# A change to a kernel

A Trainium2 kernel in raw Bass. Each change is traced through the code before it is run; then its result is given, and at the end why.

## The inputs

From the reference program:

~~~python
D_MODEL = 1024
BATCH = 1
SEQ = 1024
DEPTH = 1
HEAD_DIM = 64
SWA_Q_HEADS = 8
SWA_KV_HEADS = 2
SWA_GROUP = SWA_Q_HEADS // SWA_KV_HEADS
WINDOW = 128
FOX_HEADS = 4
MLA_HEADS = 4
MLA_Q_RANK = 256
MLA_KV_RANK = 128
MLA_NOPE_DIM = 64
MLA_ROPE_DIM = 32
MLA_V_DIM = 64
ROPE_THETA = 10000.0
REL_BUCKETS = 32
REL_MAX_DIST = 128
D_FF = 2816
CONV_WIDTH = 3
Q_BLOCK = 128
EPS = 1e-6
NEG_INF = -1e30
SWA_WIDTH = SWA_Q_HEADS * HEAD_DIM
FOX_WIDTH = FOX_HEADS * HEAD_DIM
MLA_WIDTH = MLA_HEADS * MLA_V_DIM
MIX_WIDTH = SWA_WIDTH + FOX_WIDTH + MLA_WIDTH
SWA_COLS = (SWA_Q_HEADS + 2 * SWA_KV_HEADS) * HEAD_DIM
FOX_COLS = 3 * FOX_HEADS * HEAD_DIM + FOX_HEADS
MLA_COLS = MLA_Q_RANK + MLA_KV_RANK + MLA_ROPE_DIM
IN_COLS = SWA_COLS + FOX_COLS + MLA_COLS
MLA_QK_DIM = MLA_NOPE_DIM + MLA_ROPE_DIM
GRID_W = 64
CTX_LEN = 256
N_HEADS = 8
N_KV_HEADS = 2
GQA_GROUP = N_HEADS // N_KV_HEADS
ATT_WIDTH = N_HEADS * HEAD_DIM
KV_WIDTH = N_KV_HEADS * HEAD_DIM
CONV_GROUPS = 8
def setup_inputs(seed=0):
    out = dict(first_inputs(seed))
    for name, value in second_inputs(seed + 1).items():
        if name != "x":
            out[name + "_2"] = value
    return out
def setup_inputs(seed=0):
    import zlib
    import numpy as np
    out = dict(_drawn_inputs(seed))
    spreads = {}
    factors = {'swa_sinks': 7.949,
     'conv_b': 3.275,
     'ctx_2': 6.707,
     'c_ctx_2': 3.308,
     'b_ada_2': 7.706,
     'sink_2': 8.0,
     'g_ffn_2': 5.123}
    for name, (base, spread) in spreads.items():
        noise = np.random.default_rng([zlib.crc32(name.encode()), seed]).standard_normal(out[name].shape)
        drawn = base * np.exp(spread * noise) if base else spread * noise
        out[name] = __import__('jax').numpy.asarray(drawn.astype(out[name].dtype))
    for name, factor in factors.items():
        out[name] = (out[name] * factor).astype(out[name].dtype)
    return out
~~~

## The kernel

This version passes the check below. Parts that the changes do not touch are left out, as marked.

~~~python
import math
from contextlib import ExitStack
import numpy as np
import concourse.bass as bass
from concourse import mybir
F32 = mybir.dt.float32
F32R = mybir.dt.float32r
BF16 = mybir.dt.bfloat16
U32 = mybir.dt.uint32
ALU = mybir.AluOpType
ACT = mybir.ActivationFunctionType
AX_X = mybir.AxisListType.X
P = 128
S = 1024
D = 1024
KT = D // P
NT = S // P
HALF = 512
# ... lines 19 to 25 left out
FT = FF // P
CTX = 256
NE = 16
# ... lines 29 to 31 left out
ROW = D + NE
ADA = 3 * D // 2
ITEM = 2048
COLS = {}
# ... lines 36 to 48 left out
def bass_two_blocks(nc, T):
    with ExitStack() as ctx:
        def sem(name):
            return ctx.enter_context(nc.semaphore(name))
# ... lines 53 to 68 left out
        o_hi, c_hi, o_lo, c_lo = split_views(("o_hi", 48, [4, S]), ("c_hi", 80, [4, S]), ("o_lo", 128, [4, S]), ("c_lo", 176, [4, S]))
# ... lines 70 to 73 left out
        cols = ctx.enter_context(nc.sbuf_tensor("cols", [P, NCOLS], F32))
        const = ctx.enter_context(nc.sbuf_tensor("const", [P, NCONST], F32))
        tiny = ctx.enter_context(nc.sbuf_tensor("tiny", [P, 480], F32))
        maskbf = ctx.enter_context(nc.sbuf_tensor("maskbf", [P, 3, P], BF16))
        ps = ctx.enter_context(nc.psum_tensor("ps", [P, 8, 512], F32))
        def view(kb, n):
            at = int(kb * 256)
            a = int(kb >= 96)
            return arena[a][:, at - a * 96 * 256:at - a * 96 * 256 + n]
        def view3(kb, a, b):
            return view(kb, a * b).rearrange("p (a b) -> p a b", a=a)
# ... lines 85 to 87 left out
            return const[:, CONST[name][0]:CONST[name][0] + CONST[name][1]]
        def bank(b, n=512):
            return ps[:, b, 0:n]
# ... lines 91 to 97 stand in the diff
        xT = view3(96, KT, S)
        wv = view3(64, KT, 384)
        VH = view3(128, NT, 512)
        swaq = view3(144, 4, S)
        swak = view(160, S)
        swav = view3(164, NT, 128)
        swab = view3(168, SWA_H, 256)
        mflip = view3(184, SWA_H, 256)
        sq = [view(176, S), view(180, S)]
        ssq = view(184, S)
        rstdB = view(188, S)
        probs = [view(176, S), view(180, S)]
        probsT = [view(184, S), view(188, S)]
        cq = view3(176, 2, S)
# ... lines 112 to 127 left out
        late_probs = [view(64, S), view(68, S)]
        band = view(152, 320).bitcast(BF16)
        band_last = view(153.25, 256).bitcast(BF16)
        late_probsT = [view(72, S), view(76, S)]
# ... lines 132 to 141 left out
        ctxT, hcT = view3(80, KT, CTX), view3(168, KT, CTX)
        ctx_sq, ctx_ssq, ctx_rstd = [view(88, CTX), view(89, CTX)], view(93, CTX), view(94, CTX)
        q2 = view3(128, 4, S)
        k2 = view(144, S)
        v2 = view3(148, NT, 128)
        vT = view(152, S)
        kc = view(164, CTX)
        vc = view3(165, 2, 128)
        rope2 = view3(156, 2, S)
# ... lines 151 to 173 stand in the diff
        mod = tiny[:, 128:208].rearrange("p (a b) -> p a b", b=2)
        scT = tiny[:, 208:224].rearrange("p (k b) -> p k b", b=2)
        gsc = tiny[:, 224:248].rearrange("p (a b) -> p a b", b=8)
        sinkB = tiny[:, 248:264].rearrange("p (a b) -> p a b", b=8)
        epst = tiny[:, 264:265]
# ... lines 179 to 181 left out
        vpad = tiny[:, 282:286]
# ... lines 183 to 186 left out
        rsum = tiny[:, 344:352]
        rmx = tiny[:, 352:360]
# ... lines 189 to 200 left out
        gpad = tiny[:, 417:418]
# ... lines 202 to 207 left out
        ident = con("ident")
        identb, causalb, leftb = maskbf[:, 0, :], maskbf[:, 1, :], maskbf[:, 2, :]
        ext_d = nc.dram_tensor("bias_line", (8, 384), F32, kind="Internal")
        h_d = nc.dram_tensor("routed_rows", (S, ROW), F32, kind="Internal").ap()
        acc_d = nc.dram_tensor("residual_rows", (S, D), F32, kind="Internal").ap()
        par = sem("params_loaded")
        xld = sem("x_loaded")
        wl = [sem(f"slot{s}_loaded") for s in range(12)]
# ... lines 216 to 222 left out
        s_sq = sem("square_done")
        s_add = sem("square_added")
        s_ssq = sem("squares_summed")
# ... lines 226 to 233 stand in the diff
        s_rs = sem("inverse_root_ready")
        s_h = sem("normalised")
        s_hb = sem("shifted")
        s_zn = sem("branch_scaled")
        s_x = sem("residual_added")
        tps = sem("tile_half_computed")
        evv = sem("tile_evacuated_dve")
        eva = sem("tile_evacuated_act")
# ... lines 242 to 272 left out
        s_wl = [sem("stream_slot0_loaded"), sem("stream_slot1_loaded")]
        s_whi = sem("weight_high_ready")
        s_wlo = sem("weight_low_ready")
# ... lines 276 to 286 left out
        s_act = sem("gated")
# ... lines 288 to 295 left out
        s_cx = sem("context_proj")
        s_cxe = sem("context_evacuated")
        s_rp = sem("rope2_loaded")
# ... lines 299 to 305 stand in the diff
        s_lg = sem("logits_done")
        s_rm = sem("logits_shifted")
        s_re = sem("router_exp")
        s_aff = sem("affinity_done")
        s_tkst = [sem("rows_stored0"), sem("rows_stored1")]
# ... lines 311 to 316 left out
        s_g2 = sem("gate2_computed")
        s_g2e = sem("gate2_ready")
# ... lines 319 to 332 left out
        s_lr = sem("last_rows_added")
        s_ls = sem("last_rows_stored")
        s_out = sem("stored")
# ... lines 336 to 346 stand in the diff
            def mark(self, ins):
                ins.then_inc(self.s, 1)
                self.k += 1
            def need(self):
                self.eng.wait_ge(self.s, self.base + self.k)
            def link(self, ins):
                self.mark(ins)
                self.need()
# ... lines 355 to 360 left out
        PH = ["w_in", "gate2", "expert"]
        USE = {"w_in": [4, 3, 0, 0], "gate2": [1, 1, 1, 1], "expert": [NE] * 12}
        def loads_before(ph, s):
# ... lines 364 to 370 stand in the diff
        def in2_used(i):
            return tps, 2 * T_IA + i + 1 if i < 12 else 2 * (T_CV + i - 12) + 2
        def parts_used(ph, half, g, q):
# ... lines 374 to 379 stand in the diff
            turn = [(1, e), (2, e)] if last else [(1, e), (0, e + 1), (2, e)]
            return [(j * KT + k, 4 * n + k // 2, k % 2, ee) for j, (n, ee) in enumerate(turn) for k in range(KT)]
        @block.sync
        def _(sp):
            sp.dma_start(cols[:], T["cols"]).then_inc(par, 16)
            sp.dma_start(const[:], T["const"]).then_inc(par, 16)
            sp.dma_start(fbias[0:4], T["forget_bias"].rearrange("a (h o) -> (a h) o", o=1)).then_inc(par, 16)
            sp.dma_start(sinkB[:, 0, :], T["swa_sinks"].to_broadcast([P, 8])).then_inc(par, 16)
            sp.dma_start(sinkB[:, 1, :], T["sink_2"].to_broadcast([P, 8])).then_inc(par, 16)
            sp.dma_start(relb, T["rel_bias"]).then_inc(par, 16)
            sp.dma_start(onehot, T["onehot"]).then_inc(par, 16)
            sp.dma_start(extm, T["extmask"]).then_inc(par, 16)
            for i in range(4):
                sp.dma_start(xT[:, 2 * i:2 * i + 2, :], T["xT"][:, 2 * i:2 * i + 2, :]).then_inc(xl[i], 16)
            ada = T["w_ada_2"].rearrange("l (k p) n -> (l k) p n", p=P)
            for k in range(6):
                sp.dma_start(adaA[k], ada[k, :, 0:2 * D]).then_inc(s_al[k], 16)
            sp.dma_start(wv, T["w_in_v"]).then_inc(extra, 16)
            for i in range(7):
                if i == 2:
# ... lines 400 to 405 left out
                    sp.wait_ge(s_h, KT)
# ... lines 407 to 445 left out
            for half in range(2):
# ... lines 447 to 451 left out
                for g in range(FT // 2):
                    sp.wait_ge(s_wlo, 2 * (G_DN[half] + g) - 2)
                    sp.dma_start(slot[(G_DN[half] + g) % 2], down[:, g, :]).then_inc(s_wl[(G_DN[half] + g) % 2], 16)
                    if half:
                        if g == 3:
                            sp.wait_ge(s_act, 2 * FT + 1)
                            sp.dma_start(ctxT, T["ctxT"]).then_inc(s_cl, 16)
# ... lines 459 to 466 left out
            in2 = T["w_in2"].rearrange("p (g n) -> p g n", n=ITEM)
            for g, src in enumerate(IN2):
                sp.wait_ge(s_wlo, 2 * (G_IN2 + g) - 2)
                if g == 5:
                    sp.wait_ge(s_cx, 2)
                sp.dma_start(slot[g % 2], in2[:, src, :]).then_inc(s_wl[g % 2], 16)
                if g == 0:
# ... lines 474 to 496 stand in the diff
                    if used is not None:
                        sp.wait_ge(s_elo, used + (2 * j + 2))
                    src = wx[n][e, j] if isinstance(e, int) else wx[n][bass.ds(e, 1), j].rearrange("o p a n -> p (o a) n")
                    sp.dma_start(slot[4 * n + j].rearrange("p (a n) -> p a n", a=2), src).then_inc(wl[4 * n + j], 16)
# ... lines 501 to 503 left out
            with sp.Fori(0, NE - 2) as e:
# ... lines 505 to 512 left out
            for i in range(NT):
                sp.dma_start(fin[i], acc_d[i * P:(i + 1) * P, :]).then_inc(s_fl[i], 16)
            for i in range(NT):
                sp.wait_ge(s_fo, i + 1)
                sp.dma_start(T["out"][0, i * P:(i + 1) * P, :], fin[i]).then_inc(s_out, 16)
# ... lines 518 to 520 left out
        def _(pe):
# ... lines 522 to 524 left out
            def mean(i):
                pe.wait_ge(s_ssq, i + 1)
                for t in range(NORM_N[i] // P):
                    m = pe.matmul(ps[:, NORM_PS[i], t:t + 1], NORM_AT[i][1][:, t * P:(t + 1) * P], con("mean")[:, 0:1], start=True, stop=True)
                m.then_inc(s_stat, 1)
            def spread(i):
                pe.wait_ge(s_dg, i + 1)
                for t in range(NORM_N[i] // P):
                    m = pe.matmul(ps[:, NORM_PS[i] + t // 4, (t % 4) * P:(t % 4 + 1) * P], con("mean"), NORM_AT[i][0][0][:, t * P:(t + 1) * P], start=True, stop=True)
                m.then_inc(s_bc, 1)
            def stat(i):
                mean(i)
                spread(i)
            def tile_free(t, h):
                if not isinstance(t, int) or t >= 2:
                    pe.wait_ge(evv if h == 0 else eva, t - 1)
# ... lines 541 to 619 left out
            for t in range(13):
                w = P if t < 12 else QK
                pe.wait_ge(s_ilo, 1 + t + 1)
                for h in range(2):
                    tile_free(T_IN + t, h)
                    out, hs = ps[0:w, 2 * ((T_IN + t) % 2) + h, :], slice(h * HALF, (h + 1) * HALF)
                    for k in range(KT):
                        part = slice(k * w, (k + 1) * w)
# ... lines 628 to 715 left out
            def passes(out, q, t, hi, lo, start, stop):
                w = slice(t * P, (t + 1) * P)
                pe.matmul(out, w_hi[:, q, w], hi, start=start, stop=False)
                pe.matmul(out, w_hi[:, q, w], lo, start=False, stop=False)
                return pe.matmul(out, w_lo[:, q, w], hi, start=False, stop=stop)
            def output_part(i, between={}):
# ... lines 722 to 724 left out
                for k in range(KT):
                    if k in between:
                        between[k]()
                    ks = slice(k * HALF, (k + 1) * HALF)
# ... lines 729 to 802 left out
            def input_part(t, h, i, half, between={}):
                pe.wait_ge(s_wlo, 2 * G_IN2 + i + 1)
                hi, lo = ((h_hi, h_lo), (p_hi, p_lo))[half]
# ... lines 806 to 853 left out
            def att(n, lo, hi, it, par):
# ... lines 855 to 869 left out
                return scores, lambda u: nl + CTX, values
            def units2(g, now, before=None):
                units(g, now, before, late_probs, late_probsT)
            units2(U_ATT2, att(0, 0, 1, 0, 0))
            units2(U_ATT2 + 8, att(1, -1, 1, 1, 1), att(0, 0, 1, 0, 0))
            with pe.Fori(1, NT // 2 - 1) as m:
# ... lines 876 to 882 left out
            for k in range(4):
                turn(T_AT + k, lambda h, j: att2[:, 4 * h + j, k * P:(k + 1) * P], 4)
# ... lines 885 to 924 stand in the diff
                for c in range(2):
                    m = pe.matmul(ps[:, 2 + c, :], silu_b[:, k, :], slot[k // 2][:, (k % 2) * D + c * 512:(k % 2) * D + (c + 1) * 512],
                                  start=(k == 0), stop=(k == KT - 1))
            m.then_inc(s_g2, 1)
            pe.wait_ge(s_pos, 1)
            for e in range(NE):
                if e >= 2:
                    pe.wait_ge(s_cnt, e - 1)
                for c in range(2):
                    b = 4 + 2 * (e % 2) + c
                    m = pe.matmul(ps[:, b, :], identb[0:NE, e:e + 1].to_broadcast([NE, P]), posbf[:, c * 512:(c + 1) * 512], start=True, stop=True)
                m.then_inc(s_pb, 1)
            pe.wait_ge(s_cnt, NE)
            pe.wait_ge(s_g2e, 1)
            def item(n, k, hi, lo, bank):
# ... lines 940 to 983 left out
        def _(act_e):
            ac = Chain(act_e, ach)
            sqn = [0, 0]
            def squares(i, src, ready, between={}):
                sqs, sm, _ = NORM_AT[i]
                n = NORM_N[i]
                for k in range(NORM_K[i]):
                    if k in between:
                        between[k]()
                    for w in (ready(k) or ()):
                        act_e.wait_ge(*w)
                    if k >= 3:
                        act_e.wait_ge(s_add, sqn[1] + k - 2)
                    act_e.activation(sm[:, 0:n] if k == 0 else sqs[k % 2][:, 0:n], src(k), ACT.Square).then_inc(s_sq, 1)
                sqn[1] += NORM_K[i] - 1
            def root(i):
                act_e.wait_ge(s_stat, i + 1)
                nt = NORM_N[i] // P
                act_e.activation(rms[i % 2][:, 0:nt], ps[:, NORM_PS[i], 0:nt], ACT.Sqrt, bias=epst, scale=KT / NORM_K[i]).then_inc(s_rt, 1)
            def spread(i):
                act_e.wait_ge(s_bc, i + 1)
                act_e.activation(NORM_AT[i][2][:, 0:NORM_N[i]], banks(NORM_PS[i], NORM_N[i]), ACT.Copy).then_inc(s_rs, 1)
            def norm(i):
                root(i)
                spread(i)
# ... lines 1009 to 1032 left out
            def b1(t):
                return 2 * (t % 2) + 1
            hi = slice(HALF, S)
# ... lines 1036 to 1039 left out
            for t in range(13):
# ... lines 1041 to 1046 left out
                elif t < 7:
                    dst, h = (QH, 2 * (t - 3)) if t < 5 else (KH, 2 * (t - 5))
# ... lines 1049 to 1113 left out
            def weight_high(gg, c, q, free):
                act_e.wait_ge(s_wl[c], 8 * gg + (16 - 8 * c))
                act_e.wait_ge(*free)
                act_e.activation(w_hi[:, q, :], slot[c][:, q * D:(q + 1) * D], ACT.Copy).then_inc(s_whi, 1)
# ... lines 1118 to 1163 left out
            for half in range(2):
                p0 = half * FT
                sl = G_UP[half] % 2
                def conv(j, bs=(0, 1)):
                    for b in bs:
# ... lines 1169 to 1172 left out
                        for q in range(2):
                            t = 2 * j + (q * FT + b)
                            act_e.activation(convy[b][q], ps[:, 2 * b + q, :], ACT.Identity, bias=cols[:, bass.ds(t + COLS["conv_b"][0], 1)],
                                             scale=cols[:, bass.ds(t + (COLS["conv_w"][0] + 2 * 2 * FT), 1)]).then_inc(s_ua, 1)
# ... lines 1177 to 1225 left out
            def shift(base, dst, row, b, ks=range(KT)):
                for k in ks:
                    act_e.wait_ge(s_h, base + k + 1)
                    act_e.activation(dst[:, k, :], dst[:, k, :], ACT.Identity, bias=mod[:, row + k, b:b + 1]).then_inc(s_hb, 1)
# ... lines 1230 to 1238 left out
            lo = slice(0, HALF)
# ... lines 1240 to 1257 left out
            act_e.activation(vc[:, :, :], ps[:, 5, 0:2 * P].rearrange("p (a b) -> p a b", a=2), ACT.Copy).then_inc(s_cxe, 1)
            for i in range(3):
                input_high(8 + 2 * i)
                part1(T_IB + i, vT[:, hi] if i == 0 else q2[:, 2 * i - 1, hi], HD ** -0.5 if i else 1.0)
                input_high(9 + 2 * i)
            half1(T_V2, (v2[:, NT // 2:NT, :].rearrange("p a c -> p (a c)"), ps[:, b1(T_V2), :])).then_inc(eva, 1)
            for t in range(12):
                input_high(t + 14)
                act_e.wait_ge(evv, T_CV + t + 1)
                act_e.activation(apad[:, t:t + 1], epst, ACT.Copy).then_inc(eva, 1)
            def att(g, nl):
                exps(8, g, lambda u: nl + CTX, None, late_probs, 1)
            att(U_ATT2, 2 * P)
            with act_e.Fori(1, NT - 1) as n:
                att(n * 8 + U_ATT2, 3 * P)
            att(U_ATT2 + 8 * (NT - 1), 2 * P)
            for k in range(4):
# ... lines 1275 to 1306 stand in the diff
            def silu(e, used):
                act_e.wait_ge(s_eu, used)
                if not isinstance(e, int) or e:
                    act_e.wait_ge(s_ga, e)
                act_e.activation(sgate, banks(0, D), ACT.Silu).then_inc(s_sg, 1)
            def part_high(n, sl, a, e, first=False):
# ... lines 1313 to 1315 left out
                act_e.activation(e_hi[:, (2 * sl + a) % RING, :], slot[sl][:, a * D:(a + 1) * D], ACT.Copy).then_inc(s_ehi, 1)
            def expert(e, b, last=False):
                for i, sl, a, ee in expert_items(e, last):
# ... lines 1319 to 1324 left out
                    if i == (KT + 4 if last else 2 * KT):
                        act_e.wait_ge(s_at2, e + 1)
                        act_e.activation(t_hi.rearrange("p a b -> p (a b)"), banks(4, D), ACT.Copy).then_inc(s_thi, 1)
                    part_high(expert_item(e, i), sl, a, ee)
            for b in range(2):
                act_e.wait_ge(s_tkst[b], 16 * NT)
# ... lines 1331 to 1347 left out
        def _(v):
            vc_ = Chain(v, vch)
            done = [0, 0]
            def sums(i, between={}):
                sqs, sm, rs = NORM_AT[i]
                n = NORM_N[i]
                for k in range(1, NORM_K[i]):
                    if k in between:
                        between[k]()
                    v.wait_ge(s_sq, done[0] + k + 1)
                    if k > 1:
                        v.wait_ge(s_add, done[1] + k - 1)
                    v.tensor_tensor(sm[:, 0:n], sm[:, 0:n], sqs[k % 2][:, 0:n], ALU.add).then_inc(s_add, 1)
                done[0] += NORM_K[i]
                done[1] += NORM_K[i] - 1
                v.wait_ge(s_sq, done[0])
                if done[1]:
                    v.wait_ge(s_add, done[1])
                v.tensor_copy(vpad[:, 1:2], epst).then_inc(s_ssq, 1)
            def diagonal(i):
                v.wait_ge(s_rt, i + 1)
                nt = NORM_N[i] // P
                vc_.link(v.reciprocal(rms[i % 2][:, 0:nt], rms[i % 2][:, 0:nt]))
                v.scalar_tensor_tensor(NORM_AT[i][0][0][:, 0:nt * P].rearrange("p (t c) -> p t c", t=nt), rms[i % 2][:, 0:nt].unsqueeze(2).to_broadcast([P, nt, P]), float(D),
                                       ident.unsqueeze(1).to_broadcast([P, nt, P]), ALU.mult, ALU.mult).then_inc(s_dg, 1)
            def spread_ready(i):
                v.wait_ge(s_rs, i + 1)
                return NORM_AT[i][2][:, 0:NORM_N[i]]
            def inverse(i):
                diagonal(i)
                return spread_ready(i)
# ... lines 1379 to 1389 left out
            rs = inverse(0)
# ... lines 1391 to 1395 left out
            def b0(t):
                return 2 * (t % 2)
            lo = slice(0, HALF)
# ... lines 1399 to 1409 left out
            for t in range(13):
# ... lines 1411 to 1416 left out
                elif t < 7:
                    dst, h = (QH, 2 * (t - 3)) if t < 5 else (KH, 2 * (t - 5))
# ... lines 1419 to 1431 left out
                if t == 4:
                    rs = spread_ready(1)
# ... lines 1434 to 1438 left out
                if t == 6:
                    rs = spread_ready(2)
# ... lines 1441 to 1538 left out
            hi = slice(HALF, S)
# ... lines 1540 to 1543 left out
            rs = spread_ready(3)
# ... lines 1545 to 1547 left out
            rs = spread_ready(4)
# ... lines 1549 to 1557 left out
            def split_input(half):
                hs = slice(half * HALF, (half + 1) * HALF)
# ... lines 1560 to 1581 left out
            for half in range(2):
# ... lines 1583 to 1626 left out
                rs = spread_ready(5 + 2 * half)
# ... lines 1628 to 1665 left out
            hi = slice(HALF, S)
# ... lines 1667 to 1676 left out
            rs = spread_ready(10)
# ... lines 1678 to 1693 left out
            for t in range(12):
# ... lines 1695 to 1697 left out
                c, part = t // 3, t % 3
# ... lines 1699 to 1705 left out
                elif part == 1:
                    vc_.need()
                    vc_.link(v.tensor_tensor(convu, both, convu, ALU.mult))
                    v.tensor_copy(vpad[:, 0:1], epst).then_inc(evv, 1)
# ... lines 1710 to 1712 left out
                else:
                    vc_.link(v.tensor_tensor(convm[:, c, :], both, convo, ALU.mult))
                    v.tensor_copy(vpad[:, 0:1], epst).then_inc(evv, 1)
                    v.tensor_copy(vpad[:, 1:2], epst).then_inc(s_cv, 1)
            def att(n, nl):
                at = 512 - nl
                mask = band if nl == 3 * P else band[:, P:] if isinstance(n, int) and n == 0 else band_last
                return (lambda u: banks(2 * (u % 2), 1024)[:, at:512 + CTX], lambda u: nl + CTX, lambda u: att2[:, n, hd(u):hd(u) + HD], 1, lambda u: mask)
            def units2(g, now, before=None):
                units(g, now, before, late_probs, late_probsT)
# ... lines 1723 to 1726 left out
            units2(U_END - 8, att(NT - 1, 2 * P), att(NT - 2, 3 * P))
            units2(U_END, None, att(NT - 1, 2 * P))
            for k in range(4):
# ... lines 1730 to 1774 stand in the diff
                v.tensor_scalar(cntj, banks(4 + 2 * (e % 2), S), con("slot"), None, ALU.is_le, ALU.add, accum_out=idxf[:, e:e + 1]).then_inc(s_cnt, 1)
                v.wait_ge(s_cnt, e + 1)
                v.tensor_copy(idxu[:, e:e + 1], idxf[:, e:e + 1]).then_inc(s_idx, 1)
            v.memset(vpad[:, 0:1], 0.0).then_inc(s_ys, 1)
            def columns_low(e, b):
                v.wait_ge(s_xhi, e + 1)
                v.tensor_tensor(x_lo[:, b].rearrange("p a b -> p (a b)"), banks(4, D), x_hi[:, b].rearrange("p a b -> p (a b)").bitcast(F32), ALU.subtract).then_inc(s_xe, 1)
            def part_low(n, sl, a):
                r = (2 * sl + a) % RING
                v.wait_ge(s_ehi, n + 1)
                v.tensor_tensor(e_lo[:, r, :], slot[sl][:, a * D:(a + 1) * D], e_hi[:, r, :].bitcast(F32), ALU.subtract).then_inc(s_elo, 1)
            def output(e, b, used):
# ... lines 1787 to 1789 left out
                v.scalar_tensor_tensor(yx[b], banks(6, D), gslot[b], gt2B, ALU.mult, ALU.mult).then_inc(s_ys, 1)
            def expert(e, b, last=False):
                v.wait_ge(s_gat[b], 8 * e + (16 - 8 * b))
                v.tensor_copy(gslot[b], xs[b][:, bass.ds(e + D, 1)]).then_inc(s_gs, 1)
                for i, sl, a, _ in expert_items(e, last):
# ... lines 1795 to 1798 left out
                    if i == KT + RING - 1:
                        v.wait_ge(s_sg, e + 1)
                        v.wait_ge(s_eu, expert_item(e, KT))
                        v.tensor_tensor(actx, banks(2, D), sgate, ALU.mult).then_inc(s_ga, 1)
# ... lines 1803 to 1826 left out
        def _(gp):
# ... lines 1828 to 1878 left out
            def weight_low(gg, c, q):
                gp.wait_ge(s_whi, 2 * gg + (q + 1))
                gp.tensor_tensor(w_lo[:, q, :], slot[c][:, q * D:(q + 1) * D], w_hi[:, q, :].bitcast(F32), ALU.subtract).then_inc(s_wlo, 1)
# ... lines 1882 to 1922 left out
            for n in range(2):
                weight_low(G_OUT2, G_OUT2 % 2, n)
            gp.wait_ge(tps, 2 * T_AT)
            for c in range(4):
                gp.tensor_copy(c_hi[:, c, :], convm[:, c, :]).then_inc(s_chi, 1)
            for c in range(4):
                gp.wait_ge(s_chi, c + 1)
                gp.tensor_tensor(c_lo[:, c, :], convm[:, c, :], c_hi[:, c, :].bitcast(F32), ALU.subtract).then_inc(s_clo, 1)
            gp.wait_ge(s_clo, 4)
            with gp.Fori(1, NT // 2 - 1) as m:
# ... lines 1933 to 1935 left out
                    stage(q2, bass.ds(n * P, P), b)
            gp.wait_ge(s_S, U_ATT2 + 8 * (NT - 3))
            stage(q2, slice(S - 2 * P, S - P), 0)
# ... lines 1939 to 1950 stand in the diff
                b = e % 2
                gp.wait_ge(s_idx, e + 1)
                gc.link(gp.tensor_copy(idxs[b], idxu[:, e:e + 1]))
                gp.indirect_dma_start(out=xs[b], out_offset=None, in_=h_d,
                                      in_offset=bass.IndirectOffsetOnAxis(ap=idxs[b], axis=0)).then_inc(s_gat[b], 16)
            for e in range(2):
                gather(e)
                gp.memset(gpad, 0.0).then_inc(s_yf, 1)
# ... lines 1959 to 2048 left out
def kernel(**inputs):
# ... lines 2050 to 2052 left out
    arrays, T = {}, {}
    for name, x in {**_layout(inputs), **_constants()}.items():
        x = np.ascontiguousarray(x)
        arrays["in_" + name] = x
        T[name] = nc.dram_tensor("in_" + name, x.shape, mybir.dt.from_np(x.dtype), kind="ExternalInput").ap()
    T["out"] = nc.dram_tensor("out_rows", (1, S, D), F32, kind="ExternalOutput").ap()
# ... lines 2059 to 2061 left out
~~~

## The check

Each version is built for the chip and then run in the instruction-level simulator with its race detector on. The run must end, and the outputs must be finite and agree with the reference within bounds. A version can fail by a data race, a semaphore race, a deadlock, NaN or inf, wrong values, a read of memory that it has not written, or a refusal by the build. The simulator fills memory that was never written with NaN and refuses most reads of bytes that still belong to an earlier tile.

## Change 1, to the kernel above

~~~diff
--- before.py
+++ after.py
@@ -91,7 +91,6 @@
         def banks(b, n):
             return ps[:, b:b + (n + 511) // 512, :].rearrange("p a b -> p (a b)")[:, 0:n]
         slot = [view(8 * s, ITEM) for s in range(12)]
-        hT = view3(32, KT, S)
         mixed = view3(32, NT, D)
         QH = view3(64, CH, S)
         KH = view3(96, CH, S)
@@ -151,23 +150,23 @@
         ropet2 = view(168, S)
         convu = view(192, S)
         convo = view(196, S)
-        gt1o = [view(196 + 2 * b, HALF) for b in range(2)]
         att2 = view3(32, NT, 512)
-        tok = [view(176, ROW), view(180.5, ROW)]
+        tok = [view(34, ROW), view(38.5, ROW)]
         aff = tiny[:, 0:128].rearrange("p (a b) -> p a b", a=NT)
         work = view(132, S)[0:NE]
-        lgT = view(128, S)[0:NE]
+        lgT = view(43, S)[0:NE]
+        hT = view3(144, KT, S)
         pos = view(136, S)[0:NE]
         posbf = view(140, 512)[0:NE].bitcast(BF16)
-        wr = view(142, KT * NE).rearrange("p (k e) -> p k e", k=KT)
-        cntj = view(144, S)
+        wr = view(32, KT * NE).rearrange("p (k e) -> p k e", k=KT)
+        cntj = view(192, S)
         xs = [view(96, ROW), view(100.5, ROW)]
         sgate = view(114, S)
         actx = view(118, S)
         yx = [view(148, S), view(152, S)]
         gt2B = view(156, D)
         g_fin = view(160, D)
-        silu_b = view3(164, KT, P)
+        silu_b = view3(64, KT, P)
         fin = [view(4 * i, D) for i in range(8)]
         last_rows = xs[0][:, 0:D]
         fsq = view(164, D)
@@ -226,8 +225,8 @@
         s_stat = sem("sum_broadcast")
         s_md = sem("modulation_chunk_added")
         s_fn = sem("branch_input_normalised")
-        s_zsq = sem("branch_square_done")
-        s_zadd = sem("branch_square_added")
+        s_rtp = sem("row_tile_transposed")
+        s_rte = sem("row_tile_evacuated")
         s_rt = sem("root_done")
         s_dg = sem("inverse_root_on_diagonal")
         s_bc = sem("inverse_root_broadcast")
@@ -299,7 +298,6 @@
         s_cv = sem("conv2_done")
         s_chi = sem("conv2_high_ready")
         s_clo = sem("conv2_low_ready")
-        s_x3 = sem("gated_half_added")
         s_late = sem("late_params_loaded")
         s_lgT = sem("logits_computed")
         s_lgc = sem("logits_copied")
@@ -336,11 +334,11 @@
         block = ctx.enter_context(nc.Block())
         NPAR = 8
         FIRST_ADA = [2, 2, 1, 1, 1, 1, 0, 0]
-        NORM_K = [8, 2, 1, 8, 8, 8, 8, 8, 8, 8, 8, 8, 8]
-        NORM_N = [S, S, S, HALF, HALF, HALF, HALF, HALF, HALF, CTX, HALF, HALF, S]
-        NORM_PS = [6, 6, 6, 6, 6, 6, 6, 6, 6, 5, 6, 6, 6]
+        NORM_K = [8, 2, 1, 8, 8, 8, 8, 8, 8, 8, 8, 8, 8, 8]
+        NORM_N = [S, S, S, HALF, HALF, HALF, HALF, HALF, HALF, CTX, HALF, HALF, HALF, HALF]
+        NORM_PS = [6, 6, 6, 6, 6, 6, 6, 6, 6, 5, 6, 6, 6, 6]
         NORM_AT = ([(sq, ssq, rstdB)] + [(lat_sq, lat_ssq, lat_rstd)] * 2 + [(sq, ssq, rstdB)] * 2 + [(sq, ssq, rstdB), (sq, ssq, rstdB[:, HALF:S])] * 2
-                   + [(ctx_sq, ctx_ssq, ctx_rstd), (sq, ssq, rstdB), (sq, ssq, rstdB)] + [(late_probs, late_probsT[0], late_probsT[1])])
+                   + [(ctx_sq, ctx_ssq, ctx_rstd), (sq, ssq, rstdB), (sq, ssq, rstdB)] + [(late_probs, late_probsT[0], late_probsT[1]), (late_probs, late_probsT[0], late_probsT[1][:, HALF:S])])
         class Chain:
             def __init__(self, eng, s):
                 self.eng, self.s, self.base, self.k = eng, s, 0, 0
@@ -364,7 +362,7 @@
             return sum(USE[p][s] if s < len(USE[p]) else 0 for p in PH[:PH.index(ph)])
         U_SWA, U_DENSE, U_ATT2, U_END = 0, 64, 128, 192
         T_V, T_IN, T_UQ, T_UKV, T_LV, T_MT, T_OUT, T_DN = 0, 4, 17, 21, 25, 29, 37, 45
-        T_IA, T_IB, T_V2, T_CV, T_AT, T_OUT2, T_XR, T_HR = 53, 56, 59, 60, 72, 76, 84, 92
+        T_IA, T_IB, T_V2, T_CV, T_AT, T_OUT2 = 53, 56, 59, 60, 72, 76
         IN2 = (0, 1, 2, 0, 1, 2, 3, 4, 5, 6, 7, 8)
         G_OUT, G_UP, G_DN, G_IN2, G_OUT2 = 0, (8, 41), (30, 63), 74, 86
         W_UP, W_DN = (0, 2 * FT + FT - 1), (2 * FT, 4 * FT + FT - 1)
@@ -374,6 +372,8 @@
             if ph == "down" and isinstance(g, int) and g == FT // 2 - 1 and q == 1:
                 return tps, 2 * (T_DN + 4 * half) + 8
             return s_wu, 2 * g + ((W_UP if ph == "up" else W_DN)[half] + q + 1)
+        def row_tile(j):
+            return (j // 4) % 2, 4 * (j // 8) + j % 4
         def expert_item(e, i):
             return PARTS * e + (KT + i)
         def expert_items(e, last):
@@ -474,23 +474,32 @@
                     sp.wait_ge(s_alo, 2 * FT)
                     sp.dma_start(rope2, T["rope2"]).then_inc(s_rp, 16)
             out2 = T["w_out2"].rearrange("p (g n) -> p g n", n=ITEM)
-            for g in range(KT // 2):
+            def store_row(j):
+                h, t = row_tile(j)
+                sp.wait_ge(s_rte, j + 1)
+                dst, n = (h_d, ROW) if h else (acc_d, D)
+                sp.dma_start(dst[t * P:(t + 1) * P, :], tok[j % 2][:, 0:n]).then_inc(s_tkst[j % 2], 16)
+            for g in range(KT):
                 sp.wait_ge(s_wlo, 2 * (G_OUT2 + g) - 2)
-                sp.dma_start(slot[(G_OUT2 + g) % 2], out2[:, g, :]).then_inc(s_wl[(G_OUT2 + g) % 2], 16)
+                sp.dma_start(slot[(G_OUT2 + g) % 2], out2[:, g % (KT // 2), :]).then_inc(s_wl[(G_OUT2 + g) % 2], 16)
+                if g == 1:
+                    sp.wait_ge(tps, 2 * T_OUT2)
+                    sp.dma_start(wr, T["w_router_2"][0].rearrange("(k p) e -> p k e", p=P)).then_inc(s_late, 16)
+                if g == KT - 2:
+                    store_row(0)
+            for j in range(1, 8):
+                store_row(j)
             wga = T["w_ada_2"].rearrange("l (k a p) n -> l k p a n", a=2, p=P)[0]
             sp.wait_ge(tps, 2 * (T_OUT2 + 8))
             for i in range(4):
                 sp.dma_start(slot[i].rearrange("p (a n) -> p a n", a=2), wga[i][:, :, 5 * D:6 * D]).then_inc(wl[i], 16)
-            sp.wait_ge(evv, T_OUT2 + 8)
+            for j in range(8, 2 * NT):
+                store_row(j)
             sp.dma_start(gt2B, T["b_ada_2"][:, 5 * D:6 * D].to_broadcast([P, D])).then_inc(s_late, 16)
             sp.dma_start(g_fin, T["g_final_2"].rearrange("(a d) -> a d", a=1).to_broadcast([P, D])).then_inc(s_late, 16)
-            sp.dma_start(wr, T["w_router_2"][0].rearrange("(k p) e -> p k e", p=P)).then_inc(s_late, 16)
-            for i in range(2 * NT):
-                sp.wait_ge(eva, T_XR + i + 1)
-                dst, n, t = (acc_d, D, i) if i < NT else (h_d, ROW, i - NT)
-                sp.dma_start(dst[t * P:(t + 1) * P, :], tok[i % 2][:, 0:n]).then_inc(s_tkst[i % 2], 16)
+            for b in range(2):
+                sp.wait_ge(s_tkst[b], 16 * NT)
             wx = [T[n].rearrange("l e (j a p) n -> (l e) j p a n", a=2, p=P) for n in ("w_gate_2", "w_up_2", "w_down_2")]
-            sp.wait_ge(tps, 2 * (T_HR + 8))
             sp.wait_ge(s_g2, 1)
             def expert_weights(n, e, used=None):
                 for j in range(4):
@@ -885,40 +894,66 @@
             pe.wait_ge(evv, T_OUT2)
             pe.wait_ge(eva, T_OUT2)
             pe.wait_ge(s_clo, 4)
-            with pe.Fori(0, 4) as j:
-                for b in range(2):
-                    pe.wait_ge(s_wlo, 2 * j + (2 * G_OUT2 + b + 1))
-                    for h in range(2):
-                        tile_free(2 * j + (T_OUT2 + b), h)
-                        for k in range(KT):
-                            hi, lo = (o_hi, o_lo) if k < 4 else (c_hi, c_lo)
-                            hs = slice(h * HALF, (h + 1) * HALF)
-                            i = passes(ps[:, 2 * ((T_OUT2 + b) % 2) + h, :], b, k, hi[:, k % 4, hs], lo[:, k % 4, hs], k == 0, k == KT - 1)
-                        i.then_inc(tps, 1)
-            stat(12)
-            pe.wait_ge(s_late, 48)
-            for k in range(KT):
-                pe.wait_ge(s_hb, 3 * KT + k + 1)
-                for c in range(2):
-                    m = pe.matmul(ps[0:NE, c, :], wr[:, k, :], hT[:, k, c * HALF:(c + 1) * HALF], start=(k == 0), stop=(k == KT - 1))
-            m.then_inc(s_lgT, 1)
-            pe.wait_ge(s_lgc, 1)
+            def output_part2(i, between={}):
+                t, h, half = T_OUT2 + i // 2, i % 2, i // KT
+                hs = slice(half * HALF, (half + 1) * HALF)
+                pe.wait_ge(s_wlo, 2 * G_OUT2 + i + 1)
+                tile_free(t, h)
+                for k in range(KT):
+                    if k in between:
+                        between[k]()
+                    hi, lo = (o_hi, o_lo) if k < 4 else (c_hi, c_lo)
+                    m = passes(ps[:, 2 * (t % 2) + h, :], h, k, hi[:, k % 4, hs], lo[:, k % 4, hs], k == 0, k == KT - 1)
+                m.then_inc(tps, 1)
+            def row_turn(j):
+                h, t = row_tile(j)
+                src, bank = (hT if h else xT), (4 if j < 8 else 2 * (j % 2))
+                if j < 8 or j >= 10:
+                    pe.wait_ge(s_rte, j if j <= 8 else j - 1)
+                for k in range(KT):
+                    m = pe.transpose(ps[:, bank + k // 4, (k % 4) * P:(k % 4 + 1) * P], src[:, k, t * P:(t + 1) * P], ident)
+                m.then_inc(s_rtp, 1)
+            def logits(half):
+                pe.wait_ge(s_late, 16)
+                for k in range(KT):
+                    pe.wait_ge(s_hb, (3 + half) * KT + k + 1)
+                    m = pe.matmul(ps[0:NE, 7, :], wr[:, k, :], hT[:, k, half * HALF:(half + 1) * HALF], start=(k == 0), stop=(k == KT - 1))
+                m.then_inc(s_lgT, 1)
+            def logit_rows(half):
+                pe.wait_ge(s_lgc, half + 1)
+                for i in range(4):
+                    t = 4 * half + i
+                    m = pe.transpose(ps[:, 6, i * NE:(i + 1) * NE], lgT[:, t * P:(t + 1) * P], ident[0:NE, 0:NE])
+                m.then_inc(s_lg, 1)
+            for i in range(KT):
+                output_part2(i)
+            output_part2(KT, {4: lambda: mean(12)})
+            output_part2(KT + 1, {2: lambda: spread(12)})
+            for i in range(2):
+                output_part2(KT + 2 + i, {1: lambda: row_turn(2 * i), 5: lambda: row_turn(2 * i + 1)})
+            output_part2(KT + 4, {0: lambda: logits(0), 6: lambda: logit_rows(0)})
+            output_part2(KT + 5, {5: lambda: row_turn(4)})
+            output_part2(KT + 6, {1: lambda: row_turn(5), 5: lambda: row_turn(6)})
+            output_part2(KT + 7, {1: lambda: row_turn(7)})
+            mean(13)
+            pe.wait_ge(evv, T_OUT2 + 8)
+            pe.wait_ge(eva, T_OUT2 + 8)
+            row_turn(8)
+            row_turn(9)
+            spread(13)
+            logits(1)
+            row_turn(10)
+            logit_rows(1)
+            row_turn(11)
+            pe.wait_ge(s_aff, 2)
+            pe.wait_ge(s_rte, 8)
             for i in range(NT):
-                m = pe.transpose(ps[:, 4, i * NE:(i + 1) * NE], lgT[:, i * P:(i + 1) * P], ident[0:NE, 0:NE])
-            m.then_inc(s_lg, 1)
-            pe.wait_ge(s_aff, 1)
-            for i in range(NT):
-                m = pe.transpose(ps[0:NE, 5 + i // 4, (i % 4) * P:(i % 4 + 1) * P], aff[:, i, :], ident)
+                m = pe.transpose(ps[0:NE, 4 + i // 4, (i % 4) * P:(i % 4 + 1) * P], aff[:, i, :], ident)
             m.then_inc(s_at, 1)
-            for i in range(2 * NT):
-                src, t, g = (xT, i, T_XR + i) if i < NT else (hT, i - NT, T_XR + i)
-                pe.wait_ge(eva, g - 1)
-                for k in range(KT):
-                    m = pe.transpose(ps[:, 2 * (g % 2) + k // 4, (k % 4) * P:(k % 4 + 1) * P], src[:, k, t * P:(t + 1) * P], ident)
-                    if k % 4 == 3:
-                        m.then_inc(tps, 1)
+            for j in range(12, 2 * NT):
+                row_turn(j)
             pe.wait_ge(s_sb, 1)
-            pe.wait_ge(eva, T_HR + 8)
+            pe.wait_ge(s_rte, 2 * NT)
             for k in range(KT):
                 if k % 2 == 0:
                     loaded("gate2", k // 2, 0)
@@ -1275,32 +1310,49 @@
                 g = T_AT + k
                 act_e.wait_ge(tps, 2 * g + 2)
                 act_e.activation(o_hi[:, k, :], banks(2 * (g % 4), S), ACT.Copy).then_inc(eva, 1)
-            for m in range(KT):
-                b, g = m % 2, T_OUT2 + m
-                act_e.wait_ge(tps, 2 * g + 2)
-                if m + 2 < KT:
-                    weight_high(G_OUT2 + m // 2 + 1, (G_OUT2 + m // 2 + 1) % 2, b, (tps, 2 * g + 2))
-                act_e.wait_ge(s_x3, m + 1)
-                act_e.activation(gt1o[b], ps[:, b1(g), :], ACT.Copy, scale=mod[:, 16 + m, 0:1]).then_inc(eva, 1)
-                act_e.wait_ge(evv, g + 1)
-                act_e.wait_ge(s_x3, m + 2)
-                act_e.wait_ge(s_zadd, m + 1)
-                act_e.activation(late_probs[b], xT[:, m, :], ACT.Square).then_inc(s_zsq, 1)
-            norm(12)
-            shift(51, hT, 24, 0)
-            act_e.wait_ge(s_lgT, 1)
-            act_e.activation(lgT, banks(0, S)[0:NE], ACT.Copy).then_inc(s_lgc, 1)
-            act_e.wait_ge(s_rm, 1)
-            act_e.activation(aff, aff, ACT.Exp).then_inc(s_re, 1)
-            for i in range(2 * NT):
-                g, dst = T_XR + i, tok[i % 2]
-                act_e.wait_ge(tps, 2 * g + 2)
-                if i >= 2:
-                    act_e.wait_ge(s_tkst[i % 2], 16 * (i // 2))
-                if i >= NT:
-                    act_e.wait_ge(s_aff, 1)
-                    act_e.activation(dst[:, D:ROW], aff[:, i - NT, :], ACT.Copy)
-                act_e.activation(dst[:, 0:D], banks(2 * (g % 2), D), ACT.Copy).then_inc(eva, 1)
+            def output2_high(i):
+                weight_high(G_OUT2 + i // 2, (i // 2) % 2, i % 2, (tps, 2 * T_OUT2 + i - 1))
+            def gated(i):
+                return [(eva if i % 2 else evv, T_OUT2 + i // 2 + 1)]
+            def shift_half(half, ks):
+                shift(51 + KT * half, hT[:, :, half * HALF:(half + 1) * HALF], 24, 0, ks)
+            def logits_copied(half):
+                act_e.wait_ge(s_lgT, half + 1)
+                act_e.activation(lgT[:, half * HALF:(half + 1) * HALF], ps[0:NE, 7, :], ACT.Copy).then_inc(s_lgc, 1)
+            def router_exp(half):
+                act_e.wait_ge(s_rm, half + 1)
+                act_e.activation(aff[:, 4 * half:4 * half + 4, :], aff[:, 4 * half:4 * half + 4, :], ACT.Exp).then_inc(s_re, 1)
+            def row_out(j):
+                h, t = row_tile(j)
+                act_e.wait_ge(s_rtp, j + 1)
+                if j >= 2:
+                    act_e.wait_ge(s_tkst[j % 2], 16 * (j // 2))
+                if h:
+                    act_e.wait_ge(s_aff, j // 8 + 1)
+                    act_e.activation(tok[j % 2][:, D:ROW], aff[:, t, :], ACT.Copy)
+                act_e.activation(tok[j % 2][:, 0:D], banks(4 if j < 8 else 2 * (j % 2), D), ACT.Copy).then_inc(s_rte, 1)
+            squares(12, lambda k: xT[:, k, lo], gated, {k: (lambda k=k: output2_high(k + 1)) for k in range(1, KT)})
+            output2_high(KT + 1)
+            root(12)
+            output2_high(KT + 2)
+            spread(12)
+            shift_half(0, range(4))
+            output2_high(KT + 3)
+            shift_half(0, range(4, KT))
+            squares(13, lambda k: xT[:, k, hi], lambda k: gated(KT + k),
+                    {1: lambda: (row_out(0), row_out(1), output2_high(KT + 4)), 2: lambda: (row_out(2), row_out(3), output2_high(KT + 5)),
+                     3: lambda: (logits_copied(0), router_exp(0), output2_high(KT + 6)), 4: lambda: (row_out(4), output2_high(KT + 7)),
+                     5: lambda: (row_out(5), row_out(6)), 6: lambda: row_out(7)})
+            root(13)
+            row_out(8)
+            row_out(9)
+            spread(13)
+            shift_half(1, range(KT))
+            logits_copied(1)
+            row_out(10)
+            router_exp(1)
+            for j in range(11, 2 * NT):
+                row_out(j)
             def columns(e, b):
                 act_e.wait_ge(s_xt, e + 1)
                 act_e.activation(x_hi[:, b].rearrange("p a b -> p (a b)"), banks(4, D), ACT.Copy).then_inc(s_xhi, 1)
@@ -1730,45 +1782,56 @@
                 g = T_AT + k
                 v.wait_ge(eva, g + 1)
                 v.tensor_tensor(o_lo[:, k, :], banks(2 * (g % 4), S), o_hi[:, k, :].bitcast(F32), ALU.subtract).then_inc(evv, 1)
-            v.wait_ge(tps, 2 * T_OUT2)
-            v.memset(late_probsT[0], 0.0).then_inc(s_zadd, 1)
-            with v.Fori(0, 4) as j:
-                for b in range(2):
-                    m = 2 * j + b
-                    v.wait_ge(tps, 4 * j + (2 * (T_OUT2 + b) + 1))
-                    v.scalar_tensor_tensor(xT[:, m, lo], ps[:, b0(T_OUT2 + b), :], mod[:, m + 16, 0:1], xT[:, m, lo], ALU.mult, ALU.add).then_inc(evv, 1)
-                    v.wait_ge(s_zsq, 2 * j + (b + 1))
-                    v.wait_ge(s_zadd, 2 * j + (b + 1))
-                    v.tensor_tensor(late_probsT[0], late_probsT[0], late_probs[b], ALU.add).then_inc(s_zadd, 1)
-            v.wait_ge(s_zadd, 9)
-            v.memset(vpad[:, 1:2], 0.0).then_inc(s_ssq, 1)
-            rs = inverse(12)
-            for k in range(KT):
-                v.scalar_tensor_tensor(hT[:, k, :], xT[:, k, :], gsc[:, 2, k:k + 1], rs, ALU.mult, ALU.mult).then_inc(s_h, 1)
-            v.wait_ge(s_lg, 1)
-            lg = ps[:, 4, 0:NT * NE].rearrange("p (a b) -> p a b", a=NT)
-            vc_.link(v.tensor_reduce(rmx, lg, AX_X, ALU.max))
-            v.tensor_tensor(aff, lg, rmx.unsqueeze(2).to_broadcast([P, NT, NE]), ALU.subtract).then_inc(s_rm, 1)
-            v.wait_ge(s_re, 1)
-            vc_.link(v.tensor_reduce(rsum, aff, AX_X, ALU.add))
-            vc_.link(v.reciprocal(rsum, rsum))
-            vc_.link(v.tensor_tensor(aff, aff, rsum.unsqueeze(2).to_broadcast([P, NT, NE]), ALU.mult))
-            v.tensor_copy(vpad[:, 0:1], epst).then_inc(s_aff, 1)
+            def gated(i):
+                hs, m = slice(i // KT * HALF, (i // KT + 1) * HALF), i % KT
+                v.wait_ge(tps, 2 * T_OUT2 + i + 1)
+                v.scalar_tensor_tensor(xT[:, m, hs], ps[:, b0(T_OUT2 + i // 2) + i % 2, :], mod[:, m + 16, 0:1], xT[:, m, hs],
+                                       ALU.mult, ALU.add).then_inc(eva if i % 2 else evv, 1)
+            def scaled(half, rs, ks):
+                hs = slice(half * HALF, (half + 1) * HALF)
+                for k in ks:
+                    v.scalar_tensor_tensor(hT[:, k, hs], xT[:, k, hs], gsc[:, 2, k:k + 1], rs, ALU.mult, ALU.mult).then_inc(s_h, 1)
+            def affinity(half):
+                part = slice(4 * half, 4 * half + 4)
+                lg = ps[:, 6, 0:4 * NE].rearrange("p (a b) -> p a b", a=4)
+                v.wait_ge(s_lg, half + 1)
+                vc_.link(v.tensor_reduce(rmx[:, part], lg, AX_X, ALU.max))
+                v.tensor_tensor(aff[:, part, :], lg, rmx[:, part].unsqueeze(2).to_broadcast([P, 4, NE]), ALU.subtract).then_inc(s_rm, 1)
+                v.wait_ge(s_re, half + 1)
+                vc_.link(v.tensor_reduce(rsum[:, part], aff[:, part, :], AX_X, ALU.add))
+                vc_.link(v.reciprocal(rsum[:, part], rsum[:, part]))
+                v.tensor_tensor(aff[:, part, :], aff[:, part, :], rsum[:, part].unsqueeze(2).to_broadcast([P, 4, NE]), ALU.mult).then_inc(s_aff, 1)
+            gated(0)
+            sums(12, {k: (lambda k=k: gated(k)) for k in range(1, KT)})
+            diagonal(12)
+            gated(KT)
+            rs = spread_ready(12)
+            scaled(0, rs, range(4))
+            gated(KT + 1)
+            scaled(0, rs, range(4, KT))
+            def second_gated(k):
+                gated(KT + k)
+                if k == 3:
+                    affinity(0)
+            sums(13, {k: (lambda k=k: second_gated(k)) for k in range(2, KT)})
+            scaled(1, inverse(13), range(KT))
+            affinity(1)
             for k in range(KT):
                 last = v.tensor_scalar(silu_b[:, k, :], con("mean"), scT[:, k, 0:1], float(D), ALU.mult, ALU.mult)
             last.then_inc(s_sb, 1)
             v.wait_ge(s_at, 1)
-            vc_.link(v.tensor_copy(work, ps[0:NE, 5:7, :].rearrange("p a b -> p (a b)")))
+            vc_.link(v.tensor_copy(work, ps[0:NE, 4:6, :].rearrange("p a b -> p (a b)")))
             for _ in range(CAP // 8):
                 vc_.link(v.max(top8[0:NE], work))
                 vc_.link(v.match_replace(work, top8[0:NE], work, -1.0))
             vc_.link(v.tensor_scalar(work, work, 0.0, None, ALU.is_lt))
             vc_.link(v.tensor_tensor_scan(pos, work, work, 0.0, ALU.add, ALU.max))
             v.tensor_copy(posbf, pos).then_inc(s_pos, 1)
-            v.wait_ge(s_g2, 1)
-            v.wait_ge(s_late, 48)
-            v.tensor_tensor(gt2B, banks(2, D), gt2B, ALU.add).then_inc(s_g2e, 1)
             for e in range(NE):
+                if e == 2:
+                    v.wait_ge(s_g2, 1)
+                    v.wait_ge(s_late, 48)
+                    v.tensor_tensor(gt2B, banks(2, D), gt2B, ALU.add).then_inc(s_g2e, 1)
                 if e:
                     v.wait_ge(s_cnt, e)
                 v.wait_ge(s_pb, e + 1)
@@ -1939,12 +2002,8 @@
             gp.wait_ge(s_S, U_ATT2 + 8 * (NT - 2))
             stage(q2, slice(S - P, S), 1)
             gp.wait_ge(s_stage, 2 * NT + CH)
-            gp.memset(gpad, 0.0).then_inc(s_x3, 1)
-            for m in range(KT):
-                if m + 2 < KT:
-                    weight_low(G_OUT2 + m // 2 + 1, (G_OUT2 + m // 2 + 1) % 2, m % 2)
-                gp.wait_ge(eva, T_OUT2 + m + 1)
-                gp.tensor_tensor(xT[:, m, HALF:S], xT[:, m, HALF:S], gt1o[m % 2], ALU.add).then_inc(s_x3, 1)
+            for i in range(2, 2 * KT):
+                weight_low(G_OUT2 + i // 2, (i // 2) % 2, i % 2)
             gp.wait_ge(s_tkst[0], 16 * NT)
             gp.wait_ge(s_tkst[1], 16 * NT)
             def gather(e):
~~~

### Trace

1. The hunks, in order.
- Views: hT moves 32→144 KiB; gt1o goes; tok 176→34 and 38.5, lgT 128→43, wr 142→32, cntj 144→192, silu_b 164→64.
- Semaphores: s_zsq, s_zadd and s_x3 go; s_rtp and s_rte arrive.
- Norm tables: norm 12 becomes norms 12 and 13, 512 columns each, bank 6.
- T_XR and T_HR go; row_tile(j) is added.
- SP: eight w_out2 groups (four items twice), an earlier wr load, store_row interleaved.
- PE: output_part2, row_turn, logits, logit_rows.
- ACT: output2_high, split shift and exp, row_out.
- DVE: gated on both halves (increments evv and eva), affinity per half, gt2B add inside the count loop.
- GpSimd: weight_low for i=2..15, no residual add.

2. Space below 96 KiB. In words: wr 8192–8320, tok[0] 8704–9744, tok[1] 9856–10896, lgT 11008–12032. None overlap. All lie in att2 (8192–12288). Is att2 still read? The wr load follows `sp.wait_ge(tps, 2 * T_OUT2)`=152, after every T_AT turn; ACT's writes come after later tps counts. att2 is dead.

3. hT, 144–176 KiB, covers k2, v2, band, rope2, kc and vc. Its first late write is scaled(0), after spread_ready(12), hence after output part 9. PE's attention reads precede that. c_lo at 176 and o_lo at 128–144 stay outside it. Earlier uses of the name hT, if any, are in lines left out; the printed lines use it only at the router.

4. Weights. Part i uses group 86+i//2, q=i%2; item `g % (KT // 2)` gives output chunk i%8. output2_high(i) waits tps 152+i-1, which means part i-2 has finished with w_hi[q]. For i=2 this is 153; i=9, 160; i=15, 166. Group 92 needs s_wl[0]=8*92+16=752, the 47th even-slot load; group 93 needs 8*93+8=752. SP's g=7 waits s_wlo 184, so i=11 is done and slot 1 is free. GpSimd overwrites w_lo only after s_whi, which carries the same PE wait.

5. Does `store_row(0)` before the g=7 load deadlock? It needs s_rte 1, thus row_turn(0) in part 10, thus weights of group 91. Group 93 first feeds part 14. ACT runs row_out(0), row_out(1), then output2_high(12) from group 92, already loaded. No cycle there.

6. Output banks: tile t uses 2*(t%2)+h. For part 4, t=78, tile_free waits evv 77, which gated(0) supplies; part 15, t=83, h=1, waits eva 82, which gated(11) supplies. DVE now increments eva. Can this mix with ACT's increments? DVE waited `v.wait_ge(eva, g + 1)` up to 76, the last ACT one. Ordered.

7. First norm half. ACT's square k waits for gated(k); DVE adds after s_sq. Part 8 at k=4 runs mean(12) after s_ssq 13; root follows output2_high(9), which needs only part 7. DVE diagonal(12) precedes gated(8), and part 9 at k=2 runs spread(12) on s_dg 13. ACT spread follows output2_high(10), needing part 8 only. s_h continues at 51 and then 59; s_hb runs 25–32 and then 33–40, matching `(3 + half) * KT + k + 1`.

8. Middle trip. In ACT k=3, logits_copied(0) waits for part 12's logits at k=0, whose weights 12 were already split. logit_rows(0) gives s_lg 1. DVE, after gated(11), is in affinity(0); s_rm 1 lets ACT exponentiate, s_re 1 returns. Then output2_high(14) waits tps 165. DVE's next s_sq wait comes after that. It closes.

9. Rows. row_turn j<8 uses banks 4 and 5 and waits s_rte j. row_turn(8) and (9) take banks 0–1 and 2–3 after evv and eva reach 84, all sixteen gated done. j=10 waits s_rte 9, j=11 waits 10. row_out(2) waits s_tkst[0] 16, issued at g=6; row_out(3) waits s_tkst[1] 16, issued after g=7, which needs only i=11. row_out(9) waits 64, from store_row(7). Eight stores per parity give the final 128.

10. Bank 6: mean, spread and logit_rows share it with ACT and DVE readers. mean(13) overwrites affinity(0)'s input; DVE passed s_re, which depends on s_rm, and s_ssq 14 comes later. logit_rows(1) follows s_lgc 2, after ACT's spread read. Bank 7's second logits follow s_lgc 1. Aff transposes to banks 4 and 5 follow `pe.wait_ge(s_rte, 8)`. No same-bank pair is unordered, which the Trainium skill's PSUM page asks for by bank and quadrant. Interleaved accumulations sit in other banks, so one group's first matmul does not clear another's bits.

11. Norm buffers. squares(13) rewrites late_probsT[0] after s_stat 13, late_probs[0] after s_bc 13; rstd takes the other half of late_probsT[1]. silu_b covers late_probs[0], last read by spread(13); DVE writes it after s_lg 2, later on PE.

12. Tail. gt2B and g_fin land in hT after s_rte 16, when all hT transposes are complete. s_late 16 can only be wr, since the others are issued afterwards. The gt2B add at e==2 needs s_g2, given before PE waits s_pos; s_g2e is still given before PE's wait after the loop. Gate2's banks 2 and 3 follow s_rte 16. xs over xT waits both s_tkst at 128.

13. cntj at 192–196 replaces convu, finished. The positions of e_hi, e_lo and x_hi are left out, so an overlap while DVE counts cannot be settled from the page.

14. Weighing: counts, banks and wait chains close on every trip. The riskiest new access is the tok reuse of banks 4 and 5 inside output parts, closed by `pe.wait_ge(s_rte, j if j <= 8 else j - 1)`. The residual doubts are unseen lines for hT and cntj. The forecast is that the version passes.

Verdict before the run: it passes the check (chance of passing: 77 in 100).

### Result

The version passed the check. It also gave the right result on a Trainium2 chip.

## Why change 1 passed

A near version deadlocked:

~~~text
DeadlockException: Deadlock detected!
simulate(): machine quiescent with 8 timeline(s) still parked — deadlock:
  Core 0: ACT waits for DVE, DVE waits for ACT.
  The program has branches, so an instruction said to be still to come may never run.
  Core 0: ACT is stuck at I-10391 (Activation, kernel.py:1324): logits_shifted (Sem215) is 0 and must be >= 1. DVE I-14418 (TensorTensor, kernel.py:1799) would add 1, but comes 3 instructions after I-14413, where DVE is stuck; 1 more instruction would add to it.
[cut]
~~~

From that version to this one:

~~~diff
--- before.py
+++ after.py
@@ -1811,7 +1811,7 @@
             scaled(0, rs, range(4, KT))
             def second_gated(k):
-                if k == 4:
+                gated(KT + k)
+                if k == 3:
                     affinity(0)
-                gated(KT + k)
             sums(13, {k: (lambda k=k: second_gated(k)) for k in range(2, KT)})
             scaled(1, inverse(13), range(KT))
~~~

The tightest spot is the handshake in the second norm half. In `squares(13, ...)` ACT runs its k=3 callback, `router_exp(0)`, before the fourth square. That callback waits for s_rm 1, which only DVE's affinity(0) gives. In `sums`, DVE calls `between[k]()` and only then waits for `s_sq` of square k. So affinity(0) must be issued no later than the k=3 callback.

The lines `gated(KT + k)` and `if k == 3:` do this. gated(11) waits tps 164, part 11 finished; affinity(0) then follows logits(0) and logit_rows(0) in part 12, whose weights ACT split at its k=1. No part of that chain needs the fourth square.

The near version put affinity(0) at `if k == 4:`. After gated(11), DVE waits for the fourth square; ACT must first pass router_exp(0), which waits for affinity(0), one trip later. The message shows ACT at logits_shifted 0, needing 1, and DVE's TensorTensor I-14418 three instructions beyond I-14413. The cut text does not print what I-14413 waits for; likely it is the square add at k=3. The rule, that two in-order queues must not each wait on a later instruction of the other, follows from the code and the message.

The trace in hindsight. The forecast was right. Step 8 decided it: it placed affinity(0) after gated(11) and noted that "DVE's next s_sq wait comes after that", which is exactly the order the near version lost. Step 3 is false in "hence after output part 9": spread(12) is issued at k=2 inside part 9, so its wait proves only parts 0 to 8 complete; the attention reads still precede it. The other recounted numbers hold, among them 752, 184, 165 and 128. Step 14 singled out the tok and bank 4–5 reuse as riskiest, while the near failure lies in step 8's handshake. Step 13 rested on left-out lines; the pass settles that doubt and the one over hT for the simulator, and the chip run gave the right result.

To carry over. When work is interleaved into paired producer and consumer loops on two engines, list for each trip which callback runs before which wait on both sides, and check that a value one engine needs in trip k is issued by the other before that engine waits for anything the first issues only after it has that value.
